# A change to a kernel

A Trainium2 kernel in raw Bass. Each change is traced through the code before it is run; then its result is given, and at the end why.

## The inputs

From the reference program:

~~~python
D_MODEL = 1024
BATCH = 1
SEQ = 512
DEPTH = 1
DEC_BATCH = 1
DEC_SEQ = 64
PAST_LEN = 1024
CHUNK = 64
Q_BLOCK = 128
FOX_HEADS = D_MODEL // 128
FOX_DH = 64
DIFF_HEADS = D_MODEL // 256
DIFF_DH = 64
FOX_W = FOX_HEADS * FOX_DH
DIFF_W = DIFF_HEADS * 2 * DIFF_DH
MIX_W = FOX_W + DIFF_W
IN_W = 3 * FOX_W + FOX_HEADS + 3 * DIFF_W
REL_BUCKETS = 32
REL_MAX_DIST = 128
PEER_HEADS = 8
PEER_KEYS = 128
PEER_EXPERTS = PEER_KEYS * PEER_KEYS
PEER_QDIM = 256
PEER_TOPK = 16
PEER_BLOCK = 128
LN_EPS = 1e-5
NEG_INF = -1e30
DEEP_ALPHA = (2 * DEPTH) ** 0.25
DEEP_BETA = (8 * DEPTH) ** -0.25
kernel_name = "hybrid_fox_diffattn_peer_stream_step"
_drawn_inputs = setup_inputs
def setup_inputs(seed: int = 0) -> dict:
    key = jax.random.key(seed)
    ks = jax.random.split(key, 32)
    f32 = jnp.float32
    nrm = lambda k, shape, s=1.0: jax.random.normal(k, shape, f32) * s
    col_scale = jnp.concatenate([
        jnp.ones((2 * FOX_W,), f32), jnp.full((FOX_W,), DEEP_BETA, f32),
        jnp.ones((FOX_HEADS + 2 * DIFF_W,), f32), jnp.full((DIFF_W,), DEEP_BETA, f32)])
    return {
        "x_prompt": nrm(ks[0], (BATCH, SEQ, D_MODEL)),
        "x_sample": nrm(ks[1], (DEC_BATCH, DEC_SEQ, D_MODEL)),
        "cache_fox_k": nrm(ks[2], (DEPTH, DEC_BATCH, PAST_LEN, FOX_HEADS, FOX_DH)),
        "cache_fox_v": nrm(ks[3], (DEPTH, DEC_BATCH, PAST_LEN, FOX_HEADS, FOX_DH), DEEP_BETA),
        "cache_fox_logf": jax.nn.log_sigmoid(jax.random.uniform(ks[4], (DEPTH, DEC_BATCH, PAST_LEN, FOX_HEADS), f32, 1.0, 5.0)),
        "cache_diff_k": nrm(ks[5], (DEPTH, DEC_BATCH, PAST_LEN, DIFF_HEADS, 2 * DIFF_DH)),
        "cache_diff_v": nrm(ks[6], (DEPTH, DEC_BATCH, PAST_LEN, DIFF_HEADS, 2 * DIFF_DH), DEEP_BETA),
        "w_in": nrm(ks[7], (DEPTH, D_MODEL, IN_W), D_MODEL ** -0.5) * col_scale,
        "b_f": jax.random.uniform(ks[8], (DEPTH, FOX_HEADS), f32, 1.0, 4.0),
        "lam_q1": nrm(ks[9], (DEPTH, DIFF_DH), 0.1),
        "lam_k1": nrm(ks[10], (DEPTH, DIFF_DH), 0.1),
        "lam_q2": nrm(ks[11], (DEPTH, DIFF_DH), 0.1),
        "lam_k2": nrm(ks[12], (DEPTH, DIFF_DH), 0.1),
        "subln_g": 1.0 + nrm(ks[13], (DEPTH, 2 * DIFF_DH), 0.02),
        "w_out": nrm(ks[14], (DEPTH, MIX_W, D_MODEL), MIX_W ** -0.5 * DEEP_BETA),
        "rel_bias": nrm(ks[15], (REL_BUCKETS, DIFF_HEADS), 0.5),
        "ln1_g": 1.0 + nrm(ks[16], (DEPTH, D_MODEL), 0.02),
        "ln1_b": nrm(ks[17], (DEPTH, D_MODEL), 0.02),
        "ln2_g": 1.0 + nrm(ks[18], (DEPTH, D_MODEL), 0.02),
        "ln2_b": nrm(ks[19], (DEPTH, D_MODEL), 0.02),
        "peer_wq": nrm(ks[20], (DEPTH, D_MODEL, PEER_HEADS * PEER_QDIM), D_MODEL ** -0.5),
        "peer_subkeys": nrm(ks[21], (DEPTH, PEER_HEADS, 2, PEER_KEYS, PEER_QDIM // 2), (PEER_QDIM // 2) ** -0.5),
        "peer_u": nrm(ks[22], (DEPTH, PEER_EXPERTS, D_MODEL), D_MODEL ** -0.5),
        "peer_v": nrm(ks[23], (DEPTH, PEER_EXPERTS, D_MODEL), DEEP_BETA),
    }
def setup_inputs(seed=0):
    import zlib
    import numpy as np
    out = dict(_drawn_inputs(seed))
    spreads = {}
    factors = {'cache_fox_logf': 12.473,
     'lam_q1': 3.017,
     'lam_k1': 4.803,
     'subln_g': 2.709,
     'ln2_g': 8.337,
     'ln2_b': 8.215,
     'cache_fox_k': 2.668}
    for name, (base, spread) in spreads.items():
        noise = np.random.default_rng([zlib.crc32(name.encode()), seed]).standard_normal(out[name].shape)
        drawn = base * np.exp(spread * noise) if base else spread * noise
        out[name] = __import__('jax').numpy.asarray(drawn.astype(out[name].dtype))
    for name, factor in factors.items():
        out[name] = (out[name] * factor).astype(out[name].dtype)
    return out
~~~

## The kernel

This version passes the check below. Parts that the changes do not touch are left out, as marked.

~~~python
from contextlib import ExitStack
import math
import numpy as np
import concourse.bass as bass
from concourse import mybir
ALU = mybir.AluOpType
ACT = mybir.ActivationFunctionType
AX = mybir.AxisListType
F32 = mybir.dt.float32
U32 = mybir.dt.uint32
P = 128
D = 1024
KT = D // P
SEQ, DEC, PAST = 512, 64, 1024
NBP = SEQ // P
NB = NBP + 1
FOX_HEADS, DH = 8, 64
GROUPS = 8
MATS = 2 * GROUPS
SKEYS = PAST + P
QSCALE = DH ** -0.5
MASKED = -1e30 / QSCALE
HEADS, NKEYS, TOPK = 8, 128, 16
HALVES = 2 * HEADS
CAND = TOPK * TOPK
SLOTS = HEADS * TOPK
NEG_MAX = -3.0e38
EPS = 1e-5
ALPHA = 2.0 ** 0.25
LAM_INIT = 0.8 - 0.6 * math.exp(-0.3 * 0)
BUCKETS, MAX_DIST = 32, 128
REACH = PAST + P
FLEN = REACH + SEQ
TPL = 2 * SEQ - P
PROMPT_PART = (REACH - (SEQ - P) - (P - 1), TPL + P - 1, P)
NEAR = PAST - MAX_DIST
SAMPLE_PART = (NEAR + P - (DEC - 1), MAX_DIST + DEC + DEC - 1, DEC)
SETUP_ROWS = 4
FCH = FLEN // SETUP_ROWS
SMP = NBP
LAST = NB - 1
WRING = 5
HELD = 3
X_STEPS, O_STEPS, W_STEPS = 13, 14, HEADS + 2
H_STEPS, O0_STEPS = 6, 9
def parts_of(p):
    return ((0, 1), (1, 3), (3, 8)) if p == 0 else ((0, 4),) if p == SMP else ((0, 8),)
def search_heads(p):
    return HEADS // 2 if p == SMP else HEADS
def t_plan(p):
    plan, ends = [], {h1 - 1: n for n, (_, h1) in enumerate(parts_of(p))}
    nh = search_heads(p)
    rounds = [(r if r < nh else None, r - 1 if r else None) for r in range(nh + 1)]
    if p == 0:
        rounds = [(0, None), (None, 0), (1, None)] + rounds[2:]
    for r in rounds:
        plan += [("round", r, s) for s in range(4)]
        if r[1] in ends:
            plan += [("decode", ends[r[1]], s) for s in range(5)]
    return plan
def t0_marks():
    out = []
    for steps, lo, hi in ((4, -27.3, -27.0), (4, -26.9, -26.5), (5, -25.2, -24.8), (4, -24.5, -22.0), (4, -21.0, 2.0),
                          (4, 4.0, 7.0), (5, 7.0, 10.0), (25, 10.0, 38.0)):
        out += [lo + (k + 0.5) * (hi - lo) / steps for k in range(steps)]
    return out
PART_BASE = [sum(len(parts_of(q)) for q in range(p)) for p in range(NB + 1)]
GATHERED = (0, 3, SMP)
DENSE = (1, 2)
def part_at(p, at):
    if p == SMP:
        return PART_BASE[NB]
    return PART_BASE[p] + 1 + next(n for n, (_, h1) in enumerate(parts_of(p)) if at < h1 * TOPK)
PART_STARTS = {(p, h0 * TOPK) for p in range(NB) for h0, _ in parts_of(p)}
URING, VRING = 6, 6
GRP = 4
MARKS = 16
DRING = 8
LAST_Q = len(GATHERED) - 1
JSLOTS = NBP * SLOTS + DEC
U_LAG, H_LAG = 3, 2
D_LAG = U_LAG + H_LAG + GRP - 1
V_LAG = D_LAG + 3
V_AT = V_LAG - U_LAG
J_STEPS = JSLOTS + V_LAG
def part_of(k):
    return min(k // SLOTS, NBP)
def end_of(p):
    return min((p + 1) * SLOTS, JSLOTS)
def has_row(k):
    return part_of(k) in GATHERED
def row_no(k):
    return k if k < SLOTS else k - len(DENSE) * SLOTS
MERGE = (SLOTS, NBP * SLOTS - SLOTS + 20)
def on_tensor(k):
    if part_of(k) == 0:
        return k >= 3 and (62 <= k < 122 or k % 3 != 2)
    return MERGE[1] - 20 <= k < MERGE[1]
ROWS = [k for k in range(JSLOTS) if has_row(k)]
PE_COUNT, DV_COUNT = [0], [0]
# ... lines 101 to 103 left out
def ring_plan(jobs, size):
    plan, had, last = {}, [0] * size, [None] * size
    for n, k in enumerate(jobs):
        b = n % size
        plan[k] = (b, last[b], had[b])
        last[b], had[b] = k, had[b] + 1
    return plan
def buffer_plan():
    plan, free_at, last, had = {}, [0] * (URING + VRING), [None] * (URING + VRING), [0] * (URING + VRING)
    for j in range(JSLOTS + V_AT):
        jobs = [("u", j, range(URING) if has_row(j) else range(URING + VRING), U_LAG)] if j < JSLOTS else []
        if j >= V_AT and has_row(j - V_AT):
            jobs.append(("v", j - V_AT, range(URING, URING + VRING), V_LAG))
        for table, k, allowed, lag in jobs:
            b = min(allowed, key=lambda n: (free_at[n], n))
            plan[table, k] = (b, last[b], had[b])
            last[b], had[b], free_at[b] = (table, k), had[b] + 1, k + lag + 1
    return plan
BUFFERS = buffer_plan()
D_PLAN = ring_plan(range(PE_COUNT[JSLOTS]), DRING)
def nkeys(p):
    return PAST + DEC if p == SMP else (p + 1) * P
def rounds_of(p):
    t = -(-nkeys(p) // P)
    return [(c, min(4, t - c)) for c in range(0, t, 4)]
def mats(p):
    return GROUPS if p == SMP else MATS
def a_steps(p):
    return 3 * (GROUPS - 1) + 10 if p == SMP else MATS + 5
def a_end(p):
    return MATS * p + mats(p)
BAND = 32
BIAS_ROW = SEQ + P - 1
T_ROUNDS = [mats(p) * len(rounds_of(p)) for p in range(NB)]
STAGES = {
# ... lines 139 to 143 left out
SWEEP_FROM, SWEEP, SWEEP_TO = NBP * SLOTS - SLOTS + 7.0, 412.0, JSLOTS - 2.0
def mid_slots(p):
    first, last = STAGES[p][1][0], STAGES[p][1][1] - 3
    return range(first, min(last, end_of(part_of(first))))
MID_OF = {k: p for p in range(1, SMP) for k in mid_slots(p)}
T_BASE = [sum(T_ROUNDS[:p]) for p in range(NB + 1)]
DBLK = len(DENSE) * P
HOMES = 64
CHUNKS = ((0, 54), (54, 91), (91, P))
WIDEST = max(hi - lo for lo, hi in CHUNKS)
TOK = 4
GROUPS_D = DBLK // TOK
DRING_T = 6
HOTS = 3
S_LAG, G_LAG, OUT_LAG = 1, 3, 4
ROWS_AT = 56
# ... lines 160 to 172 left out
USERS = sweep_users()
G_USERS = [u for u in USERS if u[0] == "g"]
G_INDEX = {u: n for n, u in enumerate(G_USERS)}
BANKED = [u for u in USERS if u[0] in ("t", "g", "r")]
BANK_AT = {u: n for n, u in enumerate(BANKED)}
CHUNK_OF = [next(c for c, (lo, hi) in enumerate(CHUNKS) if lo <= n < hi) for n in range(P)]
FEW = BANK_AT["g", 1, 0]
def bank_plan():
    plan, last = [], [None] * 4
    for m in range(len(BANKED)):
        bank = m % 2 if m < FEW else (m - FEW + 2) % 4
        plan.append((bank, last[bank]))
        last[bank] = m
    return plan
BANK_PLAN = bank_plan()
D_STEPS = len(USERS) + OUT_LAG
def home_pieces(c):
    lo, hi = CHUNKS[c]
    out = []
    while lo < hi:
        n = min(hi - lo, HOMES - lo % HOMES)
        out.append((lo, lo % HOMES, n))
        lo += n
    return out
def sweep_marks():
    before = USERS.index(("v", 0, 0))
    out = [SWEEP_FROM + (k + 0.5) * (SWEEP - SWEEP_FROM) / before for k in range(before)]
    cost = [{"v": 3.5, "g": 1.0, "r": 1.0}[u[0]] for u in USERS[before:]] + [1.0] * OUT_LAG
    at, total = 0.0, sum(cost)
    for c in cost:
        out.append(SWEEP + (at + 0.5 * c) * (SWEEP_TO - SWEEP) / total)
        at += c
    return out
def spans():
# ... lines 207 to 227 left out
    out.append(("d", 0, D_STEPS, 0.0, 0.0))
    out.append(("e", 0, 4, JSLOTS + 3.0, JSLOTS + 8.0))
    return out
def weave(lanes):
# ... lines 232 to 236 left out
    for _, name, p in sorted(marks):
        if name in lanes:
            if (name, p) not in live:
                live[name, p] = lanes[name](p)
            next(live[name, p])
    for lane in live.values():
        assert next(lane, None) is None
EARLY = 14
EARLY_AT = {("wo", 4): 6, ("wo", 5): 1, ("wo", 6): 1, ("wo", 7): 1, ("wq", 0): 1, ("wq", 1): 1, ("wq", 2): 1, ("wq", 3): 1, ("wq", 4): 1}
def x_tiles(p):
    return [("qk", i) for i in range(EARLY if p == 1 else 0, MATS)] + [("wv", i) for i in range(HELD, 8)]
def y_tiles(p):
    att = []
    if p == SMP:
        for g in range(GROUPS):
            att += [("ck", g), ("cv", g)]
    return att + [("wo", i) for i in range(KT)] + [("wq", i) for i in range(HALVES)]
STREAM = [(p,) + t for p in range(NB) for t in x_tiles(p) + y_tiles(p)]
WHERE = {t: n for n, t in enumerate(STREAM)}
def build(nc, a, o, scr):
    with ExitStack() as ctx:
        def sb(name, shape, dt=F32):
            return ctx.enter_context(nc.sbuf_tensor(name, shape, dt))
        def sem(name):
            return ctx.enter_context(nc.semaphore(name))
        wring = sb("wring", [P, WRING, D])
        big = sb("big", [P, HOMES * DBLK])
# ... lines 264 to 273 left out
        at_k = at_q + GROUPS * 2 * P
        sub_k = big[:, at_k:at_k + HALVES * NKEYS].rearrange("p (c n) -> p c n", n=NKEYS)
        at_x = at_k + HALVES * NKEYS
        xT = big[:, at_x:at_x + D].rearrange("p (c q) -> p c q", q=P)
# ... lines 278 to 295 left out
        NK = PAST + DEC
# ... lines 297 to 323 left out
        y_dense = [big[:, n * D:(n + 1) * D] for n in range(len(DENSE))]
        ident = sb("ident", [P, P])
        ident_a = sb("ident_a", [P, P])
        ident2 = sb("ident2", [P, P])
# ... lines 328 to 337 left out
        best_i = sb("best_i", [P, HEADS, TOPK], U32)
        pick = sb("pick", [P, 2, SLOTS], U32)
        rowid = work
        row_d = [sb(f"row_d{n}", [P, 2, SLOTS]) for n in range(len(DENSE))]
        g_d = [sb(f"g_d{n}", [P, SLOTS]) for n in range(len(DENSE))]
        hid_d = [sb(f"hid_d{n}", [P, SLOTS]) for n in range(len(DENSE))]
        g_next = sb("g_next", [P, SLOTS])
        idx = [sb(f"idx{n}", [P, SLOTS], U32) for n in range(2)] * 2 + [sb("idx2", [P, SLOTS], U32)]
        g = [sb(f"g{n}", [P, SLOTS]) for n in range(2)]
        neg_max = sb("neg_max", [P, MATS])
        row_sum = sb("row_sum", [P, MATS])
# ... lines 349 to 370 left out
        acc = ctx.enter_context(nc.psum_tensor("acc", [P, D], F32))
        mixer = ctx.enter_context(nc.psum_tensor("mixer", [P, 6 * 512], F32))
        ps_s, ps_o2, ps_t = mixer[:, 0:3 * 512], mixer[:, 3 * 512:5 * 512], mixer[:, 5 * 512:]
        ps_o = ps_o2.rearrange("p (a n) -> p a n", n=512)
        x_mid = mixer[:, D:2 * D]
        acc_p = [acc[:, 0:512], acc[:, 512:D]]
        banks = [ps_s[:, D:D + 512], ps_t[:, :], acc[:, 0:512], acc[:, 512:D]]
        acc_d = [[ps_s[:, 0:512], ps_s[:, 512:D]], [ps_o[:, 0, :], ps_o[:, 1, :]]]
        acc_d2 = [ps_s[:, 0:D], ps_o2]
# ... lines 380 to 460 left out
        bank_done = sem("bank_done")
        bank_out = sem("bank_out")
# ... lines 463 to 475 left out
        x_placed = sem("x_placed")
        acc_read = sem("acc_read")
        joined = sem("joined")
        ln2_v = sem("ln2_v")
# ... lines 480 to 486 left out
        def wait(eng, semaphore, value):
            if value > 0:
                eng.wait_ge(semaphore, value)
        class Chain:
            def __init__(self, eng, semaphore):
                self.eng, self.sem, self.n = eng, semaphore, 0
            def link(self, ins):
                self.n += 1
                ins.then_inc(self.sem, 1)
                self.eng.wait_ge(self.sem, self.n)
        def slot(p, kind, i):
            return wring[:, WHERE[(p, kind, i)] % WRING, :]
        def landed(pe, p, kind, i):
            if p == 1 and kind == "qk" and i < EARLY:
                pe.wait_ge(early_in[i], 16)
                return early[i]
            n = WHERE[(p, kind, i)]
            pe.wait_ge(w_in[n % WRING], 16 * (n // WRING + 1))
            return wring[:, n % WRING, :]
        def on_scalar(m):
            return m < FOX_HEADS or m % 2 == 0
        def head_out(eng, p, m):
            if p == SMP:
                eng.wait_ge(oA_out, 12 * SMP + m + 1)
            elif on_scalar(m):
                eng.wait_ge(oA_out, 12 * p + (m + 1 if m < FOX_HEADS else FOX_HEADS + (m - FOX_HEADS) // 2 + 1))
            else:
                eng.wait_ge(oD_out, 4 * p + (m - FOX_HEADS) // 2 + 1)
        def row_added(eng, k):
            if on_tensor(k):
                eng.wait_ge(vP_used, PE_COUNT[k + 1])
            else:
                eng.wait_ge(vD_used, DV_COUNT[k + 1])
        def keys_gone(eng):
            eng.wait_ge(o_done, MATS * SMP)
            eng.wait_ge(out_k, 16 * SMP)
            eng.wait_ge(out_v, 16 * SMP)
# ... lines 524 to 538 left out
        def x_sync(sp, p):
# ... lines 540 to 544 left out
            for kind, i in x_tiles(p):
                load(sp, p, kind, i)
                if p == 0 and (kind, i) == ("qk", 0):
                    sp.dma_start(wg[:, :, :].rearrange("p c n -> p (c n)"), a["w_g"]).then_inc(s_const, 16)
                    sp.dma_start(gbias[:, :], a["b_f"]).then_inc(s_const, 16)
                if p == 0 and (kind, i) == ("qk", 2):
                    sp.dma_start(onehot_r, a["onehot"]).then_inc(s_rel, 16)
                    sp.dma_start(relb, a["rel"]).then_inc(s_rel, 16)
                    sp.dma_start(lam_v[:, :, :].rearrange("p c n -> p (c n)"), a["lam"]).then_inc(s_lamin, 16)
                if p == 0 and (kind, i) == ("qk", 4):
                    for t in range(HELD):
                        sp.dma_start(held[:, t, :], a["w_v"][t]).then_inc(held_in, 16)
        def sample_bias(sp, h):
            if h >= 2:
                sp.wait_ge(max_done, MATS * SMP + FOX_HEADS // 2 + h - 1)
            _, n_, copies = SAMPLE_PART
            src = bass.AP(scr["srows"].tensor, h * copies * (n_ + 1) + copies - 1, [[n_, DEC], [1, MAX_DIST + DEC]])
            for r in (0, DEC):
                sp.dma_start(bias_s[1 + h % 2][r:r + DEC, NEAR:PAST + DEC], src).then_inc(sbias_in[h % 2], 16)
# ... lines 564 to 600 left out
        def y_store(sp, q):
            p = GATHERED[q]
            frames = DEC if p == SMP else P
            sp.wait_ge(y_done, q + 1)
            sp.dma_start(o["y"][p * P:p * P + frames, :], y_rows[q][0:frames, :]).then_inc(out_y[q % 2], 16)
        def sweep_loads(sp):
            for n in range(P):
# ... lines 608 to 610 left out
                elif n < WRING:
                    p0, kind0, i0 = next(t for t in reversed(STREAM) if WHERE[t] % WRING == n)
                    assert kind0 == "wq" and p0 == SMP
                    sp.wait_ge(qh_done, HALVES * SMP + i0 + 1)
                else:
# ... lines 616 to 618 left out
        def norm_row(pe, row, banks):
            for hf, bank in enumerate(banks):
                last = pe.matmul(bank, ident[64:96, 64 + row:65 + row].broadcast_to([32, P]),
                                 d_neg[64:96, hf * 512:(hf + 1) * 512], start=True, stop=True)
            return last
        def wide_row(pe, row, hf, bank):
            return pe.matmul(bank, ident[:, 64 + row:65 + row].broadcast_to([P, P]), d_neg[:, hf * 512:(hf + 1) * 512],
                             start=True, stop=True)
        def keep_warm(pe, n):
            for _ in range(n):
                pe.matmul(ps_t[:, :], ident[:, :], d_neg[:, 0:512], start=True, stop=True)
        def bias_rows(pe, rows):
            pe.wait_ge(s_rel, 32)
            pe.wait_ge(s_far, 1)
            for c in rows:
                wait(pe, s_rowc, c - 1)
                pe.matmul(ps_s[0:4, c % 2 * 512:c % 2 * 512 + FCH], relb, onehot_r[:, c * FCH:(c + 1) * FCH], start=True, stop=True)\
                    .then_inc(s_row, 1)
        def x_tensor(pe, p):
# ... lines 638 to 641 left out
            for t in range(MATS):
# ... lines 643 to 655 left out
                last.then_inc(qk_done, 1)
                if p == 0 and 3 <= t < 3 + SETUP_ROWS // 2:
                    bias_rows(pe, (2 * t - 6, 2 * t - 5))
                if t % 2:
# ... lines 660 to 674 left out
        def turned(p, n):
            return ps_o[:, 0, :] if p == SMP and n % 2 else ps_t[:, :]
        def head_sums(p, m, width):
            return ps_o[:, 1 if p else m % 2, 0:width]
        def ready(pe, p):
            pe.wait_ge(q_out, 4 * (p + 1))
            pe.wait_ge(k_out, 2 * (p + 1))
            pe.wait_ge(d_done, p + 1)
            if p == 0:
                pe.wait_ge(s_pad, 1)
                pe.wait_ge(s_made, 6)
                pe.wait_ge(ln_in, 16)
            wait(pe, sc_out, HEADS * p)
        def a_tensor(pe, p):
            nk, tb = nkeys(p), T_BASE[p]
            def scores(m):
                if not 0 <= m < MATS:
                    return
                g_, half, fox = m // 2, m % 2, m < FOX_HEADS
# ... lines 694 to 697 left out
                dst = ps_s[:, m % 2 * 512:m % 2 * 512 + nk]
                last = pe.matmul(dst, q_pad[:, g_, half, :], kT[:, g_, 0:nk], start=True, stop=not fox)
                if fox:
                    last = pe.matmul(dst, ident[:, m:m + 1].broadcast_to([P, P]), d_neg[:, 0:nk], start=False, stop=True)
                last.then_inc(s_done, 1)
            def transposes(m):
                if not 0 <= m < MATS:
                    return
                pe.wait_ge(exp_done, MATS * p + m + 1)
                wait(pe, t_out, tb + m)
                for j in range(nk // P):
                    last = pe.transpose(turned(p, m)[:, j * P:(j + 1) * P], logit_p[m % 3][:, j * P:(j + 1) * P], ident[:, :])
                last.then_inc(t_done, 1)
            def attend(m):
                if not 0 <= m < MATS:
                    return
                pe.wait_ge(t_out, tb + m + 1)
                if m == 0:
                    pe.wait_ge(v_out, 2 * (p + 1))
                if p and m:
                    head_out(pe, p, m - 1)
                elif m >= 2:
# ... lines 720 to 731 left out
        def sample_tensor(pe, p):
            nk, rounds, tb = nkeys(p), rounds_of(p), T_BASE[p]
            nr = len(rounds)
            def scores(g_):
                if not 0 <= g_ < GROUPS:
                    return
                fox = g_ < FOX_HEADS // 2
# ... lines 739 to 743 left out
                for c in range(0, nk, 512):
                    n = min(512, nk - c)
                    keys = slot(p, "ck", g_)[:, c:c + n] if c < PAST else kTs[:, g_, 0:n]
                    last = pe.matmul(ps_s[:, c:c + n], q_pair[:, g_, DEC:DEC + P], keys, start=True, stop=not fox)
                    if fox:
                        last = pe.matmul(ps_s[:, c:c + n], pairs[:, g_, :], d_neg[32:32 + FOX_HEADS, c:c + n], start=False, stop=True)
                last.then_inc(s_done, 1)
            def transposes(g_, r):
                if not 0 <= g_ < GROUPS:
                    return
                if r == 0:
# ... lines 755 to 757 left out
                for j in range(n):
                    at = (c0 + j) * P
                    keys = min(P, nk - at)
                    last = pe.transpose(turned(p, nr * g_ + r)[0:keys, j * P:(j + 1) * P], logit_s[g_ % 2][:, at:at + keys],
                                        ident[:, :])
                last.then_inc(t_done, 1)
            def attend(g_):
                if not 0 <= g_ < GROUPS:
                    return
                pe.wait_ge(t_out, tb + nr * (g_ + 1))
# ... lines 768 to 785 left out
        def h_tensor(pe, _):
            pe.wait_ge(oA_out, FOX_HEADS)
            for c in range(4):
                last = pe.transpose(ps_s[:, D + c * P:D + (c + 1) * P], x1[0][:, c * P:(c + 1) * P], ident[:, :])
            last.then_inc(mixF_done, 1)
            yield
            yield
            pe.wait_ge(mixF_out, 1)
            for c in range(4):
                wo_tile(pe, 0, c, mixT0, acc_p)
                yield
        def wo_tile(pe, p, c, mix, sums):
            w = landed(pe, p, "wo", c)
            for hf in range(2):
                last = pe.matmul(sums[hf], mix[:, c, :], w[:, hf * 512:(hf + 1) * 512], start=c == 0, stop=c == KT - 1)
            last.then_inc(wo_done, 1)
            if c == 0:
                for k in range(KT):
                    pe.matmul(sums[k // 4][:, k % 4 * P:(k % 4 + 1) * P], xT[:, k, :], ident_a[:, :], start=False, stop=False)
        def o0_tensor(pe):
# ... lines 806 to 814 left out
            for c in range(4, KT):
                last = pe.transpose(ps_s[:, (c - 4) * P:(c - 3) * P], x1[0][:, c * P:(c + 1) * P], ident[:, :])
            last.then_inc(mixT_done, 1)
            yield
# ... lines 819 to 833 left out
            for hf in range(2):
# ... lines 835 to 838 left out
                for c in range(4 * hf, 4 * hf + 4):
                    last = pe.transpose(ps_s[:, c * P:(c + 1) * P], x1[0][:, c * P:(c + 1) * P], ident[:, :])
                last.then_inc(x1T_half if hf == 0 else x1T_done, 1)
                keep_warm(pe, 1)
                yield
            yield
        def o_tensor(pe, p):
# ... lines 846 to 850 left out
            for c in range(KT):
                last = pe.transpose(ps_s[:, c * P:c * P + frames], x1[p][0:frames, c * P:(c + 1) * P], ident[0:frames, 0:frames])
            last.then_inc(mixT_done, 1)
            yield
# ... lines 855 to 872 left out
            for c in range(KT):
                last = pe.transpose(ps_s[:, c * P:(c + 1) * P], x1[p][:, c * P:(c + 1) * P], ident[:, :])
            last.then_inc(x1T_done, 1)
            yield
            yield
        def w_tensor(pe, p):
            def key_scores(h):
                pe.wait_ge(qh_out, HEADS * p + h + 1)
                if h >= 2:
                    pe.wait_ge(sc_out, HEADS * p + h - 1)
                for j in range(2):
                    last = pe.matmul(ps_s[:, h % 2 * 512 + j * P:h % 2 * 512 + (j + 1) * P], qh[h % 2][:, j * P:(j + 1) * P],
                                     sub_k[:, 2 * h + j, :], start=True, stop=True)
                last.then_inc(sc_done, 1)
            if p == 0:
                pe.wait_ge(s_subk, 16)
            pe.wait_ge(x1T_out, p + 1)
            for t in range(W_STEPS):
                if t < HEADS:
                    if t >= 2:
                        pe.wait_ge(qh_out, HEADS * p + t - 1)
                    for j in range(2):
                        if (p, t, j) == (0, 1, 1):
                            key_scores(0)
                        w = landed(pe, p, "wq", 2 * t + j).rearrange("p (c n) -> p c n", n=P)
                        for c in range(KT):
                            last = pe.matmul(ps_o[:, t % 2, j * P:(j + 1) * P], w[:, c, :], mixT[:, c, :],
                                             start=c == 0, stop=c == KT - 1)
                        last.then_inc(qh_done, 1)
                if 0 <= t - 1 < HEADS and (p, t) != (0, 1):
                    key_scores(t - 1)
                yield
        def j_tensor(pe, _):
            for j in range(J_STEPS):
                v = j - V_LAG
                if v >= 0 and has_row(v) and on_tensor(v):
                    n, q = PE_COUNT[v], GATHERED.index(part_of(v))
                    first = n == PE_COUNT[part_of(v) * SLOTS]
                    if first:
                        wait(pe, acc_read, q)
                    pe.wait_ge(diag_done, n + 1)
                    b, _, nth = BUFFERS["v", v]
                    pe.wait_ge(rows_in[b], 16 * (nth + 1))
                    for hf in range(2):
                        last = pe.matmul(acc_p[hf], diags[D_PLAN[n][0]],
                                         row_buf[b][:, hf * 512:(hf + 1) * 512], start=first, stop=n + 1 == PE_COUNT[MERGE[q]])
                    last.then_inc(vP_used, 1)
                yield
        def f_tensor(pe, q):
            if q == LAST_Q:
                pe.wait_ge(vD_used, DV_COUNT[JSLOTS])
                pe.wait_ge(bank_out, len(BANKED))
                for hf in range(2):
                    last = pe.matmul(acc_p[hf], ident2[:, :], y_rows[q][:, hf * 512:(hf + 1) * 512], start=True, stop=True)
                last.then_inc(joined, 1)
            yield
        def sweep_tensor(pe, _):
            def bank_free(u):
                b, before = BANK_PLAN[BANK_AT[u]]
                if before is not None:
                    pe.wait_ge(bank_out, before + 1)
                elif b >= 2:
                    pe.wait_ge(acc_read, LAST_Q)
                return banks[b]
            def turn(u):
                if u[1] == 0:
                    pe.wait_ge(max_done, a_end(SMP))
                    pe.wait_ge(t_out, T_BASE[NB])
                pe.wait_ge(a_made, u[1] + 1)
                bank = bank_free(u)
                for c, src in enumerate((row_d[u[1]][:, 0, :], row_d[u[1]][:, 1, :], hid_d[u[1]][:, :])):
                    last = pe.transpose(bank[:, c * P:(c + 1) * P], src, ident[:, :])
                last.then_inc(bank_done, 1)
            def shares(u):
                g_, w = G_INDEX[u], CHUNKS[u[1]][1] - CHUNKS[u[1]][0]
                pe.wait_ge(hot_done, g_ + 1)
                if g_ % 2 == 0:
                    pe.wait_ge(hot_scaled, g_ // 2 + 1)
                bank = bank_free(u)
                for t in range(TOK):
                    last = pe.matmul(bank[:, t * w:(t + 1) * w], hot_j[g_ % HOTS][:, t * P:(t + 1) * P],
                                     hot_i[g_ % HOTS][:, t * w:(t + 1) * w], start=True, stop=True)
                last.then_inc(bank_done, 1)
            def rows(u):
                bank = bank_free(u)
                pe.matmul(bank, ident[64:96, 64 + u[1]:65 + u[1]].broadcast_to([32, P]),
                          d_neg[64:96, u[2] * 512:(u[2] + 1) * 512], start=True, stop=True).then_inc(bank_done, 1)
            def residual():
                pe.wait_ge(sc_out, HEADS * NB)
                pe.wait_ge(qh_out, HEADS * NB)
                pe.wait_ge(t_out, T_BASE[NB])
                for q, p in enumerate(DENSE):
                    for hf in range(2):
                        pe.matmul(acc_d[q][hf], ident_a[:, :], x1[p][:, hf * 512:(hf + 1) * 512], start=True, stop=False)
            def spread(n):
                pe.wait_ge(bank_out, BANK_AT["g", CHUNK_OF[n], GROUPS_D - 1] + 1)
                pe.wait_ge(tile_in[n % DRING_T], 16 * (n // DRING_T + 1))
                home, w = n % HOMES, tiles[n % DRING_T]
                for q in range(len(DENSE)):
                    for hf in range(2):
                        last = pe.matmul(acc_d[q][hf], big[:, home * DBLK + q * P:home * DBLK + (q + 1) * P],
                                         w[:, hf * 512:(hf + 1) * 512], start=False, stop=n == P - 1)
                last.then_inc(spread_done, 1)
# ... lines 976 to 988 left out
        def x_scalar(act, p):
            frames = DEC if p == SMP else P
            for t in range(X_STEPS):
# ... lines 992 to 1009 left out
                if t in (10, 12):
                    hf = t // 2 - 5
                    if p == SMP and hf == 0:
                        keys_gone(act)
                    act.wait_ge(v_done, 8 * p + 4 * hf + 4)
# ... lines 1015 to 1017 left out
        def mixed_free(act, p):
            if p == 3:
                act.wait_ge(u_used, SLOTS)
                act.wait_ge(acc_made, 1)
        def a_scalar(act, p):
            nk, tb = nkeys(p), T_BASE[p]
            mixed = x1[p]
            def exps(m):
                if not 0 <= m < MATS:
                    return
                act.wait_ge(max_done, MATS * p + m + 1)
                rows = logit_p[m % 3][:, 0:nk]
                nc.scalar.activation(rows, rows, ACT.Exp, scale=-1.0, bias=neg_max[:, m:m + 1], accum_out=row_sum[:, m:m + 1])\
                    .then_inc(exp_done, 1)
            def move_pT(m):
                if not 0 <= m < MATS:
                    return
                if m >= 2:
                    act.wait_ge(o_done, MATS * p + m - 1)
                act.wait_ge(t_done, tb + m + 1)
                nc.scalar.copy(pT2[m % 2][:, 0:nk // P, :], turned(p, m)[:, 0:nk].rearrange("p (c q) -> p c q", q=P)).then_inc(t_out, 1)
            def output(m):
                if not (0 <= m < MATS and on_scalar(m)):
                    return
                if m == 0:
                    mixed_free(act, p)
                width = DH if m < FOX_HEADS else P
                col = m * DH if m < FOX_HEADS else m // 2 * P
                act.wait_ge(inv_done, MATS * p + m + 1)
                act.wait_ge(o_done, MATS * p + m + 1)
                nc.scalar.activation(mixed[:, col:col + width], head_sums(p, m, width), ACT.Copy,
                                     scale=row_inv[:, m:m + 1]).then_inc(oA_out, 1)
# ... lines 1050 to 1054 left out
        def sample_scalar(act, p):
# ... lines 1056 to 1058 left out
            def exps(g_):
                if not 0 <= g_ < GROUPS:
                    return
                act.wait_ge(max_done, MATS * p + g_ + 1)
                rows = logit_s[g_ % 2][:, 0:nk]
                nc.scalar.activation(rows, rows, ACT.Exp, scale=-1.0, bias=neg_max[:, g_:g_ + 1], accum_out=row_sum[:, g_:g_ + 1])\
                    .then_inc(exp_done, 1)
            def move_pT(g_, r):
                if not 0 <= g_ < GROUPS:
                    return
                c0, n = rounds[r]
                keys = min(P, nk - c0 * P)
                if g_ >= 2 and r == 0:
                    act.wait_ge(o_done, MATS * p + g_ - 1)
                act.wait_ge(t_done, tb + nr * g_ + r + 1)
                nc.scalar.copy(pT_s[g_ % 2][0:keys, c0:c0 + n, :],
                               turned(p, nr * g_ + r)[0:keys, 0:n * P].rearrange("p (c q) -> p c q", q=P)).then_inc(t_out, 1)
            def output(g_):
                if not 0 <= g_ < GROUPS:
                    return
                if g_ == 0:
# ... lines 1080 to 1097 left out
        def h_scalar(act, _):
            for t in range(H_STEPS):
                if t == 1:
                    act.wait_ge(mixF_done, 1)
                    nc.scalar.copy(mixT0[:, 0:4, :], ps_s[:, D:D + 512].rearrange("p (c q) -> p c q", q=P)).then_inc(mixF_out, 1)
                yield
# ... lines 1104 to 1149 left out
            def query(h):
                if 0 <= h < HEADS:
                    act.wait_ge(qh_done, HALVES * p + 2 * h + 2)
                    if h >= 2:
                        act.wait_ge(sc_done, HEADS * p + h - 1)
                    nc.scalar.copy(qh[h % 2][:, 0:2 * P], ps_o[:, h % 2, 0:2 * P]).then_inc(qh_out, 1)
            def score(h):
                if 0 <= h < HEADS:
                    act.wait_ge(sc_done, HEADS * p + h + 1)
                    if h == 0:
                        wait(act, pick_done, PART_BASE[p])
                    r, at = slice(0, P), h
                    if p == SMP:
                        r, at = slice(h // 4 * DEC, (h // 4 + 1) * DEC), h % 4
                    nc.scalar.copy(sc_flat[r, at * 2 * P:(at + 1) * 2 * P], ps_s[r, h % 2 * 512:h % 2 * 512 + 2 * P]).then_inc(sc_out, 1)
# ... lines 1165 to 1171 left out
        def t_scalar(act, p):
            for kind, n, s in t_plan(p):
                if (kind, s) == ("decode", 0):
                    act.wait_ge(top_done, PART_BASE[p] + n + 1)
                    h0, h1 = parts_of(p)[n]
                    nc.scalar.activation(g_next[:, h0 * TOPK:h1 * TOPK], best_v[:, h0:h1, :].rearrange("p h k -> p (h k)"),
                                         ACT.Exp).then_inc(gexp_done, 1)
                yield
        def j_scalar(act, _):
            for j in range(J_STEPS):
                k = j - U_LAG - H_LAG
                if 0 <= k < JSLOTS and has_row(k) and k % GRP == GRP - 1:
                    s, nth = row_no(k) - GRP + 1, row_no(k) // GRP
                    c, p = s % MARKS, part_of(k)
                    at = k - GRP + 1 - p * SLOTS
                    act.wait_ge(u_used, k + 1)
                    if s >= MARKS:
# ... lines 1189 to 1202 left out
                v = j - D_LAG
                if 0 <= v < JSLOTS and has_row(v):
                    p = part_of(v)
                    q = GATHERED.index(p)
                    if v == p * SLOTS:
                        act.wait_ge(x1_done, p + 1)
                        if q == 0:
# ... lines 1210 to 1220 left out
                    if on_tensor(v):
                        n = PE_COUNT[v]
                        b, before, _ = D_PLAN[n]
                        if before is not None:
                            act.wait_ge(vP_used, before + 1)
                        nc.scalar.activation(diags[b], ident[:, :], ACT.Copy,
                                             scale=coef[:, row_no(v) % MARKS:row_no(v) % MARKS + 1]).then_inc(diag_done, 1)
                yield
        def b_scalar(act, n):
            act.wait_ge(u_used, end_of(DENSE[n]))
            nc.scalar.activation(hid_d[n][:, :], hid_d[n][:, :], ACT.Gelu).then_inc(gelu_d, 1)
            yield
            yield
        def f_scalar(act, q):
            act.wait_ge(ln2_v, q + 1)
            nc.scalar.activation(rstd2[:, q % 2, 0:1], mv2[:, q % 2, 1:2], ACT.Sqrt, bias=eps[:, 0:1]).then_inc(ln2_r, 1)
            yield
        def c_scalar(act, p):
            of = part_of(mid_slots(p).start)
            act.wait_ge(x1_done, of + 1)
            act.wait_ge(v_out, 2 * (p + 1))
            for hf in range(2):
                last = nc.scalar.copy(x_mid[:, hf * 512:(hf + 1) * 512], x1[of][:, hf * 512:(hf + 1) * 512])
            last.then_inc(x_placed, 1)
            yield
        def sweep_scalar(act, _):
            def scale(u):
                g_, w = G_INDEX[u], CHUNKS[u[1]][1] - CHUNKS[u[1]][0]
                act.wait_ge(hot_done, g_ + 1)
                for t in range(TOK):
                    cols = hot_i[g_ % HOTS][:, t * w:(t + 1) * w]
                    last = nc.scalar.activation(cols, cols, ACT.Copy, scale=jig[:, 2, u[2] * TOK + t:u[2] * TOK + t + 1])
                last.then_inc(hot_scaled, 1)
# ... lines 1254 to 1268 left out
            for s in range(D_STEPS):
                if S_LAG <= s < len(USERS) + S_LAG and USERS[s - S_LAG][0] == "g" and G_INDEX[USERS[s - S_LAG]] % 2 == 0:
                    scale(USERS[s - S_LAG])
                if s >= OUT_LAG and USERS[s - OUT_LAG] in BANK_AT:
                    u = USERS[s - OUT_LAG]
                    bank = banks[BANK_PLAN[BANK_AT[u]][0]]
# ... lines 1275 to 1286 left out
        def e_scalar(act, _):
            for t in range(4):
                if t == 1:
                    for q in range(len(DENSE)):
                        act.wait_ge(lnd_v, q + 1)
                        nc.scalar.activation(rstd[:, q:q + 1], mvd[q][:, 1:2], ACT.Sqrt, bias=eps[:, 0:1]).then_inc(lnd_r, 1)
                yield
        def x_vector(dve, p, chain):
# ... lines 1295 to 1297 left out
            for t in range(X_STEPS):
# ... lines 1299 to 1323 left out
                if t == 9:
                    dve.wait_ge(logf_done, p + 1)
                    if p == SMP:
# ... lines 1327 to 1332 left out
                        nc.vector.tensor_copy(pairs.rearrange("p g (h q) -> p (g h) q", q=DEC),
                                              ident[32:32 + FOX_HEADS, 32:32 + FOX_HEADS].unsqueeze(2).broadcast_to([FOX_HEADS, FOX_HEADS, DEC]))
                        nc.vector.tensor_scalar(dd, dd, -1.0 / QSCALE, None, ALU.mult).then_inc(d_done, 1)
                    else:
# ... lines 1337 to 1341 left out
                if t in (6, 8):
                    q = t // 2 - 1
                    dve.wait_ge(qk_done, MATS * p + 4 * q + 4)
                    if p == SMP and q == 2:
                        keys_gone(dve)
                    frames = DEC if p == SMP else P
# ... lines 1348 to 1350 left out
        def a_vector(dve, p, chain):
            nk, tb, link = nkeys(p), T_BASE[p], chain.link
            mixed = x1[p]
            def logits(m):
                if not 0 <= m < MATS:
                    return
                if m >= 3:
                    dve.wait_ge(t_done, tb + m - 2)
                if m == 0:
                    wait(dve, sc_done, HEADS * p)
                    if p == 0:
                        dve.wait_ge(s_tmask, 2)
                if p == 0 and m == FOX_HEADS:
                    dve.wait_ge(s_tin, 16 * 4 * P // BAND)
                    dve.wait_ge(s_tmask, 3)
# ... lines 1366 to 1371 left out
            def inverse(m):
                if not 0 <= m < MATS:
                    return
                dve.wait_ge(exp_done, MATS * p + m + 1)
                last = nc.vector.reciprocal(row_inv[:, m:m + 1], row_sum[:, m:m + 1])
                if not on_scalar(m):
                    link(last)
                    last = nc.vector.tensor_scalar(row_inv[:, m:m + 1], row_inv[:, m:m + 1], lam_s[:, 5:6], None, ALU.mult)
                last.then_inc(inv_done, 1)
            def merge(m):
                if not 0 <= m < MATS or on_scalar(m):
                    return
                dst = mixed[:, m // 2 * P:(m // 2 + 1) * P]
                dve.wait_ge(inv_done, MATS * p + m + 1)
                dve.wait_ge(o_done, MATS * p + m + 1)
                head_out(dve, p, m - 1)
                nc.vector.scalar_tensor_tensor(dst, head_sums(p, m, P), row_inv[:, m:m + 1], dst, ALU.mult, ALU.add)\
                    .then_inc(oD_out, 1)
# ... lines 1390 to 1394 left out
        def sample_vector(dve, p, chain):
            nk, nr, tb, link = nkeys(p), len(rounds_of(p)), T_BASE[p], chain.link
            def logits(g_):
                if not 0 <= g_ < GROUPS:
                    return
                if g_ >= 2:
# ... lines 1401 to 1409 left out
            def inverse(g_):
                if not 0 <= g_ < GROUPS:
                    return
                dve.wait_ge(exp_done, MATS * p + g_ + 1)
                last = nc.vector.reciprocal(row_inv[:, g_:g_ + 1], row_sum[:, g_:g_ + 1])
                if g_ >= FOX_HEADS // 2:
                    link(last)
                    last = nc.vector.tensor_scalar(row_inv[DEC:P, g_:g_ + 1], row_inv[DEC:P, g_:g_ + 1], lam_s[DEC:P, 5:6], None, ALU.mult)
                last.then_inc(inv_done, 1)
# ... lines 1419 to 1505 left out
        def t_vector(dve, p, chain):
# ... lines 1507 to 1512 left out
            def last_eight(h):
                return nc.vector.max_index(best_i[:, h, 8:16], best_v[:, h, 8:16], cand2[:, :])
            def search(heads, s):
                r, h = heads
                halves = (2 * r, 2 * r + 1) if r is not None else ()
                if s == 0:
                    for n in halves:
                        dve.wait_ge(sc_out, HEADS * p + (r + 4 if p == SMP else r) + 1)
                        last = nc.vector.max(top_v[:, n, 0:8], sc[:, n, :])
                    if h is not None:
                        if h and all(h1 != h for _, h1 in parts_of(p)):
                            last_eight(h - 1)
                        last = nc.vector.tensor_tensor(c3, tv[:, h, 0, :].unsqueeze(2).broadcast_to([P, TOPK, TOPK]),
                                                       tv[:, h, 1, :].unsqueeze(1).broadcast_to([P, TOPK, TOPK]), ALU.add)
                elif s == 1:
                    for n in halves:
                        nc.vector.max_index(top_i[:, n, 0:8], top_v[:, n, 0:8], sc[:, n, :])
                        last = nc.vector.match_replace(work[:, n % 2, :], top_v[:, n, 0:8], sc[:, n, :], NEG_MAX)
                    if h is not None:
                        last = nc.vector.max(best_v[:, h, 0:8], cand[:, :])
                elif s == 2:
                    for n in halves:
                        last = nc.vector.max(top_v[:, n, 8:16], work[:, n % 2, :])
                    if h is not None:
                        nc.vector.max_index(best_i[:, h, 0:8], best_v[:, h, 0:8], cand[:, :])
                        last = nc.vector.match_replace(cand2[:, :], best_v[:, h, 0:8], cand[:, :], NEG_MAX)
                else:
                    for n in halves:
                        last = nc.vector.max_index(top_i[:, n, 8:16], top_v[:, n, 8:16], work[:, n % 2, :])
                    if h is not None:
                        last = nc.vector.max(best_v[:, h, 8:16], cand2[:, :])
                link(last)
# ... lines 1545 to 1553 left out
                def same(half):
                    link(nc.vector.tensor_tensor(oh3, pick[:, half, cols].unsqueeze(2).broadcast_to([P, nh * TOPK, TOPK]),
                                                 iota16[:, :].unsqueeze(1).broadcast_to([P, nh * TOPK, TOPK]), ALU.is_equal))
                def number(half):
                    link(nc.vector.tensor_tensor(oh4, oh4, ti[:, h0:h1, half, :].unsqueeze(2).broadcast_to([P, nh, TOPK, TOPK]),
                                                 ALU.mult))
# ... lines 1560 to 1592 left out
        def j_vector(dve, _):
            for j in range(J_STEPS):
                k = j - U_LAG
                if 0 <= k < JSLOTS:
                    p = part_of(k)
                    if k == p * SLOTS:
                        dve.wait_ge(x1_done, p + 1)
                    if has_row(k):
                        s = row_no(k)
                        if s % GRP == 0 and s >= MARKS:
                            dve.wait_ge(gelu_done, (s - MARKS) // GRP + 1)
                        h = hid[:, s % MARKS:s % MARKS + 1]
                    else:
                        h = hid_d[DENSE.index(p)][:, k - p * SLOTS:k - p * SLOTS + 1]
                    b, _, nth = BUFFERS["u", k]
                    dve.wait_ge(rows_in[b], 16 * (nth + 1))
# ... lines 1609 to 1614 left out
                v = j - V_LAG
                if v >= 0 and has_row(v) and not on_tensor(v):
                    p, n = part_of(v), DV_COUNT[v]
                    q, c = GATHERED.index(p), row_no(v) % MARKS
                    dve.wait_ge(coef_done, row_no(v) // GRP + 1)
                    if n == DV_COUNT[p * SLOTS]:
                        dve.wait_ge(acc_made, q + 1)
                    else:
                        dve.wait_ge(vD_used, n)
                    if q == 1:
                        dve.wait_ge(acc_read, 2)
                    b, _, nth = BUFFERS["v", v]
                    dve.wait_ge(rows_in[b], 16 * (nth + 1))
# ... lines 1628 to 1630 left out
        def b_vector(dve, n):
            yield
            dve.wait_ge(gelu_d, n + 1)
            dve.wait_ge(pick_done, PART_BASE[DENSE[n]] + 1)
            nc.vector.tensor_tensor(hid_d[n][:, :], hid_d[n][:, :], g_d[n][:, :], ALU.mult).then_inc(a_made, 1)
            yield
        def f_vector(dve, q, chain):
            link, y, n = chain.link, y_rows[q], q % 2
            wait(dve, vD_used, DV_COUNT[end_of(GATHERED[q])])
            if q == LAST_Q:
                dve.wait_ge(joined, 1)
                y = acc
            else:
                dve.wait_ge(acc_read, q + 1)
            for hf in range(2):
                last = nc.vector.bn_stats(stats2[:, n, hf, :], y[:, hf * 512:(hf + 1) * 512])
# ... lines 1647 to 1649 left out
        def m_vector(dve, q):
            dve.wait_ge(vP_used, PE_COUNT[MERGE[q]])
            wait(dve, vD_used, DV_COUNT[MERGE[q]])
            dve.wait_ge(acc_made, q + 1)
            nc.vector.tensor_tensor(y_rows[q], y_rows[q], acc[:, :], ALU.add).then_inc(acc_read, 1)
            yield
        def rows_made(dve):
            dve.wait_ge(bank_out, BANK_AT["r", 3, 1] + 1)
        def n_vector(dve, q, chain):
            link, y, n = chain.link, y_rows[q], q % 2
            dve.wait_ge(ln2_r, q + 1)
            link(nc.vector.reciprocal(rstd2[:, n, 1:2], rstd2[:, n, 0:1]))
            link(nc.vector.tensor_scalar(y[:, :], (acc if q == LAST_Q else y)[:, :], mv2[:, n, 0:1], rstd2[:, n, 1:2],
                                         ALU.subtract, ALU.mult))
            yield
            rows_made(dve)
            link(nc.vector.tensor_tensor(y[:, :], y[:, :], ln2_rows[:, 0:D], ALU.mult))
            nc.vector.tensor_tensor(y[:, :], y[:, :], ln2_rows[:, D:2 * D], ALU.add).then_inc(y_done, 1)
            yield
        def sweep_vector(dve, _, chain):
# ... lines 1670 to 1689 left out
            for s in range(D_STEPS):
                if s < len(USERS) and USERS[s][0] == "g":
                    hots(USERS[s])
                yield
# ... lines 1694 to 1714 left out
        def gather(pool, table, k):
            p = part_of(k)
            at = k - p * SLOTS
            b, before, _ = BUFFERS[table, k]
            if table == "u" and (p, at) in PART_STARTS:
                pool.wait_ge(idx_done, part_at(p, at))
            if before is None:
# ... lines 1722 to 1731 left out
        def _(sp):
# ... lines 1733 to 1735 left out
            sp.dma_start(d_neg[64:68, 0:D], a["ln"]).then_inc(ln_in, 16)
            sp.dma_start(sub_k[:, :, :].rearrange("p c n -> p (c n)"), a["sub_k"]).then_inc(s_subk, 16)
            y_sync(sp, 0)
            for p in range(1, NB):
# ... lines 1740 to 1785 left out
            def copies(first, n, copies_, name, h, signal):
                dst = bass.AP(scr[name].tensor, h * copies_ * (n + 1), [[n + 1, copies_], [1, n]])
                src = bass.AP(scr["row"].tensor, h * FLEN + first, [[0, copies_], [1, n]])
                pool.dma_start(dst, src).then_inc(signal, 16)
# ... lines 1790 to 1811 left out
        def _(pe):
            weave({"x": lambda p: x_tensor(pe, p), "a": lambda p: sample_tensor(pe, p) if p == SMP else a_tensor(pe, p), "h": lambda p: h_tensor(pe, p), "o": lambda p: o_tensor(pe, p) if p else o0_tensor(pe), "w": lambda p: w_tensor(pe, p), "j": lambda p: j_tensor(pe, p),
                   "d": lambda p: sweep_tensor(pe, p), "f": lambda p: f_tensor(pe, p)})
        @block.scalar
        def _(act):
            for c in range(SETUP_ROWS):
                act.wait_ge(s_row, c + 1)
                nc.scalar.mul(row_stage[:, c * FCH:(c + 1) * FCH], ps_s[0:4, c % 2 * 512:c % 2 * 512 + FCH], 1.0 / QSCALE)\
                    .then_inc(s_rowc, 1)
            act.wait_ge(s_lam, 1)
            act.wait_ge(s_made, 1)
            nc.scalar.activation(lam_s[:, 2:4], lam_s[:, 0:2], ACT.Exp).then_inc(s_lame, 1)
            weave({"x": lambda p: x_scalar(act, p), "a": lambda p: sample_scalar(act, p) if p == SMP else a_scalar(act, p), "h": lambda p: h_scalar(act, p), "o": lambda p: o_scalar(act, p) if p else o0_scalar(act), "w": lambda p: w_scalar(act, p), "t": lambda p: t_scalar(act, p),
                   "j": lambda p: j_scalar(act, p), "b": lambda p: b_scalar(act, p), "f": lambda p: f_scalar(act, p), "c": lambda p: c_scalar(act, p),
                   "d": lambda p: sweep_scalar(act, p), "e": lambda p: e_scalar(act, p)})
# ... lines 1827 to 1846 left out
            def o_lane(p):
                if p == 0:
                    dve.wait_ge(s_subln, 16)
                    chain.link(nc.vector.tensor_scalar(subln[:, :], subln[:, :], 1.0 - LAM_INIT, None, ALU.mult))
                return o_vector(dve, p, chain) if p else o0_vector(dve, chain)
# ... lines 1852 to 1854 left out
def _bucket(rel):
    half, exact = BUCKETS // 2, BUCKETS // 4
    n = abs(rel)
    steps = sum(n ** (half - exact) >= exact ** (half - exact) * (MAX_DIST // exact) ** k for k in range(1, half - exact))
    return (half if rel > 0 else 0) + (n if n < exact else exact + steps)
def kernel(**inputs):
# ... lines 1861 to 1863 left out
    def blocks(v):
        s = v[1]
        return np.concatenate([v[0].reshape(NBP, P, D), np.concatenate([s, s])[None]])
    def tiled(w):
        k, n = w.shape
        return w.reshape(k // P, P, n // P, P).transpose(2, 1, 0, 3).reshape(n // P, P, -1)
# ... lines 1870 to 1898 left out
    ins = {k: nc.dram_tensor(f"in_{k}", v.shape, mybir.dt.from_np(v.dtype), kind="ExternalInput").ap()
           for k, v in arrays.items()}
    o = {k: nc.dram_tensor(f"out_{k}", s, F32, kind="ExternalOutput").ap() for k, s in outs.items()}
    scr = {k: nc.dram_tensor(f"scr_{k}", s, F32, kind="Internal").ap()
# ... lines 1903 to 1915 left out
~~~

## The check

Each version is built for the chip and then run in the instruction-level simulator with its race detector on. The run must end, and the outputs must be finite and agree with the reference within bounds. A version can fail by a data race, a semaphore race, a deadlock, NaN or inf, wrong values, a read of memory that it has not written, or a refusal by the build. The simulator fills memory that was never written with NaN and refuses most reads of bytes that still belong to an earlier tile.

## Change 1, to the kernel above

~~~diff
--- before.py
+++ after.py
@@ -917,6 +917,11 @@
                         last = pe.matmul(acc_p[hf], diags[D_PLAN[n][0]],
                                          row_buf[b][:, hf * 512:(hf + 1) * 512], start=first, stop=n + 1 == PE_COUNT[MERGE[q]])
                     last.then_inc(vP_used, 1)
+                if 0 <= v < JSLOTS and not has_row(v):
+                    if v == SLOTS:
+                        pe.wait_ge(acc_read, 1)
+                    for n in range(2):
+                        pe.matmul(acc[:, n * P:(n + 1) * P], ident[:, :], ident[:, :], start=True, stop=True)
                 yield
         def f_tensor(pe, q):
             if q == LAST_Q:
~~~

### Trace

1. The diff has one hunk, in `j_tensor`. For `0 <= v < JSLOTS and not has_row(v)` it adds two fp32 matmuls of `ident` by `ident` into `acc[:, 0:128]` and `acc[:, 128:256]`, both in the first bank of `acc`. At `v == SLOTS` it first adds `pe.wait_ge(acc_read, 1)`. No increment, tile or semaphore is added.

2. Trips. `V_LAG` is 3+2+3+3 = 11 and `JSLOTS` = 4*128+64 = 576. `has_row` is false for parts 1 and 2, so `v` runs 128..383 and `j` runs 139..394. At j=138, v=127 takes the old branch (127 % 3 = 1, so `on_tensor`). At j=139, v=128 waits and writes. At j=260, v=249 writes only. At j=394, v=383 writes last. At j=395, v=384 takes the old branch again. That is 512 matmuls.

3. Operand legality: the output is 128 partitions by 128 fp32 columns, inside one 2 KiB bank. Both inputs are the SBUF tensor `ident`, which the earlier transposes already use as a full 128x128 operand. TensorE writing PSUM is its only legal output. `ident` is only read, so the `diags` activations that read it at the same time do not conflict.

4. Do the new writes destroy part 0's sum in `acc` before it is merged? `m_vector(0)` waits `vP_used` for `PE_COUNT[128]`, then adds `acc[:, :]` into `y_rows[0]` with `.then_inc(acc_read, 1)`. The increment is on the reading instruction and so means completion. Value 1 can only come from this first merge: the second waits `PE_COUNT[404]`, whose matmuls follow in PE order. `pe.wait_ge(acc_read, 1)` closes both the lost sum and the bank collision that the PSUM page of the Trainium skill describes between a PE write and a VectorE read.

5. Does a later part 0 reader still want `acc`? `f_vector(0)` sets `y = y_rows[q]` and uses `acc` only for `LAST_Q`; `n_vector` chooses the same way. Both are clear of the window.

6. Part 3: its first tensor row is k=384. There `first` is true, `wait(pe, acc_read, 1)` is already met, and the matmul has `start=True` over each full 512-column half. The Trainium skill's PSUM page says such a matmul clears the bits of the bank over the quadrants it writes and overwrites. The identity values in columns 0:256 vanish. Matmuls complete in program order on TensorE, so the last warm write at v=383 is finished before v=384's write and before `m_vector(1)` reads on `vP_used`. Between 128 and 383 no accumulation group of this lane is open.

7. Other users of `acc`. `h_tensor` uses `acc_p` for block 0's projection, long before its x1 rows feed part 0. The sweep uses `banks[2]` and `banks[3]`, but only after `pe.wait_ge(acc_read, LAST_Q)`, value 2, which follows the k=384..403 matmuls. `f_tensor` writes at the end. Each is ordered on PE or by that wait.

8. `o_tensor` for blocks 1 to 3 has its projection left out. Block 1's projection would fall where part 0 is accumulating in `acc`, and `o_tensor` is one body for all p, so a sum held there is unlikely; the printed lines do not settle it. The output operand of the left-out `j_vector` lines is also unseen. No guess is made about either.

9. Could the new wait deadlock? PE stops at j=139 until DVE runs `m_vector(0)`. That needs `vP_used` at `PE_COUNT[128]`, given by PE at j<=138, plus `DV_COUNT[128]` and `acc_made` 1, neither of which comes from later PE work on the printed lines. DVE must reach the merge without needing PE work issued after j=139. `spans` is left out.

10. A printed line constrains the second merge: `j_vector` for q=1 has `dve.wait_ge(acc_read, 2)`, first met at v=405, since v=404 is DVE's own first row after the merge point; correction: 404 is not `on_tensor`, so it is met at v=404, j=415 = `MERGE[1] + V_LAG`. DVE executes the merge itself, so `m(1)` must be woven before that step or the passing kernel would hang. If `m(0)` follows the same rule from `MERGE[0]` = 128, it stands before j=139 in DVE's order, and PE's stop at j=139 comes no earlier than its mark. Everything DVE needs first then lies ahead of the stop on PE. The placement of `m(0)` itself remains unseen, a residual risk only.

11. Weighing: no printed line shows a fault. The riskiest access is the write to `acc[:, 0:128]` at v=128 against the merge's read, closed by `pe.wait_ge(acc_read, 1)`; the values left behind are overwritten by the `start=True` matmul at k=384. The residual risks are a deadlock through an unusual weave and a hidden use of `acc`. The forecast is a pass.

Verdict before the run: it passes the check (chance of passing: 86 in 100).

### Result

The version passed the check. It also gave the right result on a Trainium2 chip.

## Why change 1 passed

A near version failed with a data race:

~~~text
RaceCondition: Single-core race (core 0)
WRITE(big) without proper synchronization with prior op READ(big) which is PE instruction #2786, but this WRITE is only synchronized with PE instructions through #2781.
Prior Instruction I-8355 :  PE Matmult out=[dt.float32@acc_set:[[1024, 128], [1, 256]]] in=[dt.float32@big_set+13312:[[16384, 128], [1, 256]], dt.float32@ident_set:[[128, 128], [1, 128]]] start_tensor_calc=True stop_tensor_calc=True tile_size=(128, 128) tile_position=(0, 0) 
Current Instruction I-11977 : ACT TensorCopy wait:S[bank_done]>=4 out=[dt.float32@big_set+4:[[16384, 128], [256, 54], [1, 4]]] in=[dt.float32@mixer_set+2560:[[3072, 128], [1, 54], [54, 4]]]  update:S[bank_out]++1
~~~

From that version to this one:

~~~diff
--- before.py
+++ after.py
@@ -921,5 +921,6 @@
                     if v == SLOTS:
                         pe.wait_ge(acc_read, 1)
-                    pe.matmul(acc[:, 0:256], ident[:, :], sub_k[:, 0:2, :].rearrange("p c n -> p (c n)"), start=True, stop=True)
+                    for n in range(2):
+                        pe.matmul(acc[:, n * P:(n + 1) * P], ident[:, :], ident[:, :], start=True, stop=True)
                 yield
         def f_tensor(pe, q):
~~~

Two places could break. The first is the result bank. The new matmuls overwrite part of `acc`, where part 0's sum lies until `m_vector(0)` adds it. `pe.wait_ge(acc_read, 1)` at `v == SLOTS` holds them back, because the increment sits on the reading add. The values they leave are replaced at k=384, where `first` gives `start=True` over both halves.

The second is the operand, and the near version's run shows it. That version had the same wait but read `sub_k`, a view of `big`. The message puts the read at elements 13312 to 13567 of each partition. The sweep reuses `big`: the ACT copy writes 4 elements at 4 + 256n for n = 0..53, and n = 52 gives 13316 to 13319, inside the read. ACT waited only for `bank_done` >= 4, which orders PE through #2781; the read was #2786. Nothing on PE's later matmuls told ACT that `sub_k` was free.

This version reads only `ident`, a tensor of its own. No printed line writes it beside the sweep; its setup is left out. The rule comes from the message: an engine's write needs synchronization with every earlier read of those bytes by another engine, and a semaphore value covers only the PE instructions up to its increment.

The trace in hindsight. The forecast was right. Step 4 decided the `acc` side, and step 3 touched the operand side with "`ident` is only read", though without asking whether other operands in `big` would be reused. False: step 8, "`o_tensor` is one body for all p"; the weave calls `o_tensor(pe, p) if p else o0_tensor(pe)`, so it serves only nonzero p. Step 8 also guessed at left-out projection lines, and steps 9 and 10 rested on the left-out `spans`. The passing run settles for this build that the new wait does not deadlock and that no hidden use of `acc` collides in the simulator. The separate chip run gave the right result. The counts hold: V_LAG 11, v 128 to 383, 512 matmuls, second merge bound 404, j=415.

To carry over. When extra matmuls are added to a long loop, check their input operands as well as their output bank: an operand viewed inside a buffer that a later phase refills needs its last read ordered before that refill.
